# A change to a kernel

A Trainium2 kernel in Tile. Each change is traced through the code before it is run; then its result is given, and at the end why.

## The inputs

From the reference program:

~~~python
D_MODEL = 1024
BATCH = 1
SEQ = 256
DEPTH = 2
HEAD_DIM = 64
N_HEADS = D_MODEL // HEAD_DIM
N_MIXERS = 4
GROUP_HEADS = N_HEADS // N_MIXERS
GROUP_WIDTH = GROUP_HEADS * HEAD_DIM
D_FF = 4 * D_MODEL
NORM_EPS = 1e-6
Q_BLOCK = 128
NEG_INF = -1e30
FORCE = 1e30
TINY = 1e-30
N_BUCKETS = 32
MAX_DISTANCE = 128
N_BIAS_HEADS = 3 * GROUP_HEADS
MOBA_BLOCK = 256
MOBA_TOPK = 3
MOBA_Q_CHUNK = 64
NSA_KV_DIM = HEAD_DIM
CMP_LEN = 32
CMP_STRIDE = 16
CMP_HIDDEN = 256
SLC_LEN = 64
SLC_TOPN = 4
WINDOW = 512
DIFF_HALF = HEAD_DIM // 2
SPLIT_SIZES = ((GROUP_WIDTH,) * 3
               + (GROUP_WIDTH,) * 3
               + (GROUP_WIDTH,)
               + (NSA_KV_DIM,) * 6
               + (3 * GROUP_HEADS,)
               + (GROUP_WIDTH,) * 3)
D_IN = sum(SPLIT_SIZES)
kernel_name = "hybrid_sb_moba_nsa_diff_block"
_drawn_inputs = setup_inputs
def setup_inputs(seed: int = 0) -> dict:
    key = jax.random.key(seed)
    ks = jax.random.split(key, 17)
    f32 = jnp.float32
    def nrm(k, shape, scale):
        return jax.random.normal(k, shape, f32) * scale
    return {
        "x": nrm(ks[0], (BATCH, SEQ, D_MODEL), 1.0),
        "w_in": nrm(ks[1], (DEPTH, D_MODEL, D_IN), D_MODEL ** -0.5),
        "w_out": nrm(ks[2], (DEPTH, D_MODEL, D_MODEL), D_MODEL ** -0.5),
        "w_up": nrm(ks[3], (DEPTH, D_MODEL, D_FF), D_MODEL ** -0.5),
        "w_down": nrm(ks[4], (DEPTH, D_FF, D_MODEL), D_FF ** -0.5),
        "norm_attn": 1.0 + nrm(ks[5], (DEPTH, D_MODEL), 0.05),
        "norm_mlp": 1.0 + nrm(ks[6], (DEPTH, D_MODEL), 0.05),
        "cmp_pos_k": nrm(ks[7], (DEPTH, CMP_LEN, HEAD_DIM), 0.1),
        "cmp_pos_v": nrm(ks[8], (DEPTH, CMP_LEN, HEAD_DIM), 0.1),
        "cmp_k_w1": nrm(ks[9], (DEPTH, CMP_LEN * HEAD_DIM, CMP_HIDDEN), (CMP_LEN * HEAD_DIM) ** -0.5),
        "cmp_k_w2": nrm(ks[10], (DEPTH, CMP_HIDDEN, HEAD_DIM), CMP_HIDDEN ** -0.5),
        "cmp_v_w1": nrm(ks[11], (DEPTH, CMP_LEN * HEAD_DIM, CMP_HIDDEN), (CMP_LEN * HEAD_DIM) ** -0.5),
        "cmp_v_w2": nrm(ks[12], (DEPTH, CMP_HIDDEN, HEAD_DIM), CMP_HIDDEN ** -0.5),
        "diff_lambda": nrm(ks[13], (DEPTH, 4, DIFF_HALF), 0.1),
        "diff_subln": 1.0 + nrm(ks[14], (DEPTH, HEAD_DIM), 0.05),
        "rel_bias": nrm(ks[15], (N_BUCKETS, N_BIAS_HEADS), 0.2),
        "final_norm": 1.0 + nrm(ks[16], (D_MODEL,), 0.05),
    }
def setup_inputs(seed=0):
    import zlib
    import numpy as np
    out = dict(_drawn_inputs(seed))
    spreads = {}
    factors = {'cmp_pos_k': 27.529, 'cmp_pos_v': 3.232, 'diff_lambda': 11.904}
    for name, (base, spread) in spreads.items():
        noise = np.random.default_rng([zlib.crc32(name.encode()), seed]).standard_normal(out[name].shape)
        drawn = base * np.exp(spread * noise) if base else spread * noise
        out[name] = jnp.asarray(drawn.astype(out[name].dtype))
    for name, factor in factors.items():
        out[name] = (out[name] * factor).astype(out[name].dtype)
    return out
~~~

## The kernel

This version passes the check below. Parts that the changes do not touch are left out, as marked.

~~~python
import math
from contextlib import ExitStack
import numpy as np
import concourse.bass as bass
import concourse.tile as tile
from concourse import mybir
from concourse._compat import with_exitstack
F32 = mybir.dt.float32
F32R = mybir.dt.float32r
AF = mybir.ActivationFunctionType
ALU = mybir.AluOpType
PSUM = bass.MemoryType.PSUM
DEPTH = 2
D = 1024
SEQ = 256
D_IN = 2956
EPS = 1e-6
TINY = 1e-30
NEG = -1e30
N_CMP = 15
GROUPS = (("nqk", 512), ("vg", 396), ("sqk", 512), ("dqk", 512), ("v2", 512), ("mqk", 512))
GOFF = {}
_o = 0
for _n, _w in GROUPS:
    GOFF[_n] = _o
    _o += 8 * _w
# ... lines 27 to 29 left out
    col = {n: np.arange(start[i], start[i + 1]) for i, n in enumerate(names)}
# ... lines 31 to 34 left out
C_ID, C_TRI, C_BD, C_MSB, C_S, C_VAL, C_ONE = 0, 128, 256, 384, 640, 656, 658
C_N = 659
# ... lines 37 to 62 left out
def trunk(ctx: ExitStack, tc: tile.TileContext, x, w_in, w_out, w_up, w_down, gains, pos, cw1, cw2,
          lamv, subln, table, fnorm, cst, hot, rows, out, dbg=None):
    nc = tc.nc
    R = lambda ap: ap.bitcast(F32R)
    F = lambda ap: ap.bitcast(F32)
    cp = ctx.enter_context(tc.tile_pool(name="consts", bufs=1))
    wp = ctx.enter_context(tc.tile_pool(name="weights", bufs=1))
    ap = ctx.enter_context(tc.tile_pool(name="acts", bufs=1))
    pp = ctx.enter_context(tc.tile_pool(name="psum", bufs=1, space=PSUM))
    def ps_acc():
        return pp.tile([128, 512], F32, name="acc", tag="acc", bufs=4)
    def ps_att():
        return pp.tile([128, 512], F32, name="att", tag="att", bufs=3)
    def ps_av():
        return pp.tile([128, 512], F32, name="av", tag="av", bufs=1)
    def t2(dt=F32):
        return ap.tile([128, 512], dt, name="t2", tag="t2", bufs=10)
    def small(n, dt=F32):
        return ap.tile([128, n], dt, name=f"sm{n}", tag=f"sm{n}", bufs=8)
    def mm(o, a, b, start, stop):
        nc.tensor.matmul(o, a, b, start=start, stop=stop, skip_group_check=True)
    cnt = [0]
    def evac(o, i):
        cnt[0] += 1
        if cnt[0] % 2:
            nc.scalar.activation(o, i, AF.Copy)
        else:
            nc.vector.tensor_copy(o, i)
    def split(hi, lo, src):
        nc.scalar.activation(hi, src, AF.Copy)
        nc.vector.tensor_sub(lo, src, F(hi))
    nc.scalar.preload_act_table_set("natural_log_exp_and_others")
    xs = cp.tile([128, 2, D], F32, name="xs")
# ... lines 96 to 98 left out
    c = cp.tile([128, C_N], F32, name="cst")
    nc.scalar.dma_start(c, cst)
    gn = cp.tile([128, 2 * DEPTH, 8], F32, name="gains")
    nc.scalar.dma_start(gn, gains)
    ident = c[:, C_ID:C_ID + 128]
    idr = cp.tile([128, 128], F32R, name="idr")
    nc.vector.tensor_copy(idr, ident)
    msb = cp.tile([128, 256], F32R, name="msb")
    nc.vector.tensor_copy(msb, c[:, C_MSB:C_MSB + 256])
    negone = cp.tile([128, 128], F32, name="negone")
    nc.vector.memset(negone, -1.0)
    half = cp.tile([128, 2], F32, name="half")
    nc.vector.memset(half, -0.5)
    onecol = c[:, C_ONE:C_ONE + 1]
    Bt = cp.tile([128, 12, 256], F32, name="Bt")
    Bc = cp.tile([128, 2, 4, 16], F32, name="Bc")
    lam = cp.tile([128, DEPTH], F32, name="lam")
    gsub = cp.tile([128, DEPTH], F32, name="gsub")
    def setup_bias():
        tb = ap.tile([32, 12], F32, name="tb")
# ... lines 119 to 121 left out
        rt = ap.tile([12, 513], F32, name="rt", tag="rt")
# ... lines 123 to 127 left out
        scr = nc.dram_tensor("bias_scratch", (12, 512), F32).ap()
# ... lines 129 to 139 left out
        nc.vector.tensor_copy(Bc[:, 0, :, 0:7], Bt[:, 4:8, 159:256:16])
    def setup_small():
        lv = t2()
        nc.scalar.dma_start(lv[:, :DEPTH * 128], lamv.to_broadcast([128, DEPTH * 128]))
        d = small(4)
        scr = t2()
        for l in range(DEPTH):
            for i in range(2):
                b = l * 128 + i * 64
                nc.vector.scalar_tensor_tensor(scr[:, :32], lv[:, b:b + 32], 1.0, lv[:, b + 32:b + 64],
                                               op0=ALU.mult, op1=ALU.mult, accum_out=d[:, 2 * l + i:2 * l + i + 1])
        e = small(4)
        nc.scalar.activation(e, d, AF.Exp)
        for l in range(DEPTH):
            li = 0.8 - 0.6 * math.exp(-0.3 * l)
            nc.vector.scalar_tensor_tensor(lam[:, l:l + 1], e[:, 2 * l:2 * l + 1], li,
                                           e[:, 2 * l + 1:2 * l + 2], op0=ALU.add, op1=ALU.subtract)
        sl = small(2)
        nc.scalar.dma_start(sl, subln)
        for l in range(DEPTH):
            li = 0.8 - 0.6 * math.exp(-0.3 * l)
            nc.vector.tensor_scalar_mul(gsub[:, l:l + 1], sl[:, l:l + 1], 1.0 - li)
    def wstream(src, n, parts):
        raw = wp.tile([128, 2048], F32, name="wraw", tag="wraw", bufs=3)
        nc.sync.dma_start(raw[:, :n], src)
        m = n // parts
        for i in range(parts):
            hi = wp.tile([128, 1024], F32R, name="whi", tag="whi", bufs=4)
            lo = wp.tile([128, 1024], F32R, name="wlo", tag="wlo", bufs=4)
            split(hi[:, :m], lo[:, :m], raw[:, i * m:(i + 1) * m])
            yield hi, lo
    def make_xT(gi):
        xh = ap.tile([128, 8, 256], F32R, name="xh", tag="xh", bufs=1)
        xl = ap.tile([128, 8, 256], F32R, name="xl", tag="xl", bufs=1)
        for k2 in range(4):
            p = ps_att()
            for kk in range(2):
                for t in range(2):
                    k = 2 * k2 + kk
                    nc.tensor.transpose(p[:, kk * 256 + t * 128:kk * 256 + (t + 1) * 128],
                                        xs[:, t, k * 128:(k + 1) * 128], ident)
            for kk in range(2):
                k = 2 * k2 + kk
                g = gn[:, gi, k:k + 1]
                pk = p[:, kk * 256:(kk + 1) * 256]
                nc.scalar.activation(xh[:, k], pk, AF.Copy, scale=g)
                nc.vector.scalar_tensor_tensor(xl[:, k], pk, g, F(xh[:, k]), op0=ALU.mult, op1=ALU.subtract)
        return xh, xl
    def meansq():
        s4, ms = small(4), small(2)
        for t in range(2):
            for f in range(2):
                nc.scalar.activation(t2(), xs[:, t, f * 512:(f + 1) * 512], AF.Square,
                                     accum_out=s4[:, 2 * t + f:2 * t + f + 1])
        s4 = s4.rearrange("p (t f) -> p t f", t=2)
        nc.vector.tensor_tensor(ms, s4[:, :, 0], s4[:, :, 1], op=ALU.add)
        nc.vector.tensor_scalar(ms, ms, 1.0 / D, EPS, op0=ALU.mult, op1=ALU.add)
        return ms
    def make_rstd():
        ms = meansq()
        r = small(2)
        nc.gpsimd.tensor_tensor(r, ms, half, op=ALU.pow)
        return r
    def proj(l, name, xT):
        n = dict(GROUPS)[name]
        xh, xl = xT
        o = GOFF[name]
        acc = [ps_acc(), ps_acc()]
        k = 0
        for piece in range(2):
            for hi, lo in wstream(w_in[l, :, o + piece * 4 * n:o + (piece + 1) * 4 * n], 4 * n, 2):
                for kk in range(2):
                    wh, wl = hi[:, kk * n:(kk + 1) * n], lo[:, kk * n:(kk + 1) * n]
                    for t in range(2):
                        sl = slice(t * 128, (t + 1) * 128)
                        mm(acc[t][:, :n], xh[:, k, sl], wh, k == 0, False)
                        mm(acc[t][:, :n], xl[:, k, sl], wh, False, False)
                        mm(acc[t][:, :n], xh[:, k, sl], wl, False, k == 7)
                    k += 1
        return acc
    def evac_qk(acc, rstd, qscale=None, w=64):
        nh = 256 // w
        res = []
        if qscale is not None:
            r8 = small(2)
            nc.vector.tensor_scalar_mul(r8, rstd, qscale)
        for t in range(2):
            qk = ap.tile([128, 1536], F32R, name="qk", tag="qk", bufs=4)
            q = qk[:, 0:768].rearrange("p (h i d) -> p h i d", h=nh, i=3)
            if w == 64:
                k = qk[:, 768:1280].rearrange("p (h i d) -> p h i d", h=nh, i=2)
                khi, klo = k[:, :, 0, :], k[:, :, 1, :]
            else:
                k = qk[:, 768:1536].rearrange("p (h i d) -> p h i d", h=nh, i=3)
                khi, klo = k[:, :, 0:2, :], k[:, :, 2, :]
            pq = acc[t][:, 0:256].rearrange("p (h d) -> p h d", h=nh)
            pk = acc[t][:, 256:512].rearrange("p (h d) -> p h d", h=nh)
            dup = lambda a: a.unsqueeze(2).to_broadcast([128, nh, 2, w])
            sk = rstd[:, t:t + 1]
            sq = sk if qscale is None else r8[:, t:t + 1]
            nc.scalar.activation(q[:, :, 0::2, :], dup(pq), AF.Copy, scale=sq)
            nc.scalar.activation(khi, pk if w == 64 else dup(pk), AF.Copy, scale=sk)
            nc.vector.scalar_tensor_tensor(q[:, :, 1, :], pq, sq, F(q[:, :, 0, :]),
                                           op0=ALU.mult, op1=ALU.subtract)
            nc.vector.scalar_tensor_tensor(klo, pk, sk, F(k[:, :, 0, :]), op0=ALU.mult, op1=ALU.subtract)
            res.append(qk)
        return res
    def transposed(qk, c0, c1, m=128):
        p = R(ps_att())
        for i, col in enumerate((c0, c1)):
            for t in range(2):
                nc.tensor.transpose(p[:m, i * 256 + t * 128:i * 256 + (t + 1) * 128], qk[t][:, col:col + m], idr)
        o = ap.tile([128, 2, 256], F32R, name="qt", tag="qt", bufs=11)
        evac(o[:m].rearrange("p a b -> p (a b)"), F(p[:m]))
        return o
    def q_parts(qk, h):
        return transposed(qk, 192 * h, 192 * h + 64)
    def k_parts(qk, h):
        return transposed(qk, 768 + 128 * h, 768 + 128 * (h + 1))
    def soft_scores(p, P, bias, scale, nm, sm):
        nc.vector.tensor_tensor_reduce(out=P, in0=p, in1=bias, scale=-scale, scalar=3e38,
                                       op0=ALU.add, op1=ALU.min, accum_out=nm)
        nc.scalar.activation(P, P, AF.Exp, bias=nm, scale=-1.0, accum_out=sm)
    def pt_blocks(P):
        p = ps_att()
        nc.tensor.transpose(p[:, 0:128], P[:, 256:384], ident)
        nc.tensor.transpose(p[:, 128:256], P[:, 0:128], ident)
        nc.tensor.transpose(p[:, 256:384], P[:, 128:256], ident)
        o = t2()
        evac(o[:, :384], p[:, :384])
        return o
    def av(oT, hh, PT, v0, v1, start, stop):
        o = oT[64 * hh:64 * hh + 64]
        mm(o[:, 0:256], v0, PT[:, 0:256], start, False)
        mm(o[:, 128:256], v1, PT[:, 256:384], False, stop)
    def to_mix(src):
        h = ap.tile([128, 256], F32R, name="mixh", tag="mix", bufs=16)
        lo = ap.tile([128, 256], F32R, name="mixl", tag="mix", bufs=16)
        nc.scalar.activation(h, src, AF.Copy)
        nc.vector.tensor_sub(lo, src, F(h))
        return h, lo
    def softmax_head(qt, kt, bias_h, scale):
        p = ps_att()
        for o, sl, n in ((0, slice(128, 256), 256), (256, slice(0, 128), 128)):
            mm(p[:, o:o + n], qt[:, 0, sl], kt[:, :n], True, False)
            mm(p[:, o:o + n], qt[:, 1, sl], kt[:, :n], False, True)
        P = t2()
        nm, sm = small(2), small(2)
        soft_scores(p[:, 0:256], P[:, 0:256], Bt[:, bias_h, :], scale, nm[:, 1:2], sm[:, 1:2])
        soft_scores(p[:, 256:384], P[:, 256:384], Bt[:, bias_h, 128:256], scale, nm[:, 0:1], sm[:, 0:1])
        return P, sm
    def recip(sm, n):
        r = small(n)
        nc.vector.tensor_scalar_max(r, sm, TINY)
        nc.vector.reciprocal(r, r)
        return r
    def moba(qk, V):
        res = []
        for pr in range(2):
            kts = k_parts(qk, 2 * pr)
            oT = None
            for i in range(2):
                h = 2 * pr + i
                P, sm = softmax_head(q_parts(qk, h), kts[:, i], h, 0.125)
                r = recip(sm, 2)
                nc.vector.tensor_scalar_mul(P[:, 0:256], P[:, 0:256], r[:, 1:2])
                nc.vector.tensor_scalar_mul(P[:, 256:384], P[:, 256:384], r[:, 0:1])
                PT = pt_blocks(P)
                if oT is None:
                    oT = ps_av()
                av(oT, i, PT, V[:, 0, 256 + 64 * h:256 + 64 * h + 64], V[:, 1, 256 + 64 * h:256 + 64 * h + 64],
                   True, True)
            res.append(to_mix(oT[:, :256]))
        return res
    def diff(qk, V, l):
        res = []
        for pr in range(2):
            oT = None
            for i in range(2):
                h = 2 * pr + i
                qt = transposed(qk, 192 * h, 192 * h + 96, 96)
                kt = transposed(qk, 768 + 192 * h, 768 + 192 * h + 96, 96)
                sm, nm = small(4), small(4)
                Ps = []
                for j in range(2):
                    p = ps_att()
                    mm(p[:, 0:256], qt[:96, j, 128:256], kt[:96, j], True, True)
                    mm(p[:, 256:384], qt[:96, j, 0:128], kt[:96, j, 0:128], True, True)
                    P = t2()
                    for t, o, n in ((1, 0, 256), (0, 256, 128)):
                        cc = 2 * j + t
                        soft_scores(p[:, o:o + n], P[:, o:o + n], Bt[:, 8 + h, 256 - n:256], 32 ** -0.5,
                                    nm[:, cc:cc + 1], sm[:, cc:cc + 1])
                    Ps.append(P)
                r = recip(sm, 4)
                nc.vector.tensor_scalar_mul(r[:, 2:4], r[:, 2:4], lam[:, l:l + 1])
                for t, o, n in ((1, 0, 256), (0, 256, 128)):
                    nc.vector.tensor_scalar_mul(Ps[1][:, o:o + n], Ps[1][:, o:o + n], r[:, 2 + t:3 + t])
                    nc.vector.scalar_tensor_tensor(Ps[0][:, o:o + n], Ps[0][:, o:o + n], r[:, t:t + 1],
                                                   Ps[1][:, o:o + n], op0=ALU.mult, op1=ALU.subtract)
                PT = pt_blocks(Ps[0])
                if oT is None:
                    oT = ps_av()
                av(oT, i, PT, V[:, 0, 64 * h:64 * h + 64], V[:, 1, 64 * h:64 * h + 64], True, True)
            sq = t2()
            nc.scalar.activation(sq[:, :256], oT[:, :256], AF.Square)
            mp = ps_att()
            mm(mp[:, :256], c[:, C_BD:C_BD + 128], sq[:, :256], True, True)
            rs = t2()
            nc.vector.tensor_scalar_add(rs[:, :256], mp[:, :256], EPS)
            v, y = rs[:, :256], rs[:, 256:512]
            nc.scalar.activation(y, v, AF.Ln)
            nc.scalar.activation(y, y, AF.Exp, scale=-0.5)
            w = t2()
            nc.vector.tensor_mul(w[:, :256], y, y)
            nc.vector.scalar_tensor_tensor(w[:, :256], w[:, :256], -0.5, v, op0=ALU.mult, op1=ALU.mult)
            nc.vector.scalar_tensor_tensor(y, w[:, :256], 1.5, y, op0=ALU.add, op1=ALU.mult)
            on = t2()
            nc.vector.scalar_tensor_tensor(on[:, :256], oT[:, :256], gsub[:, l:l + 1], y,
                                           op0=ALU.mult, op1=ALU.mult)
            res.append(to_mix(on[:, :256]))
        return res
    def stick(qk, V):
        res = []
        two = lambda a: a.rearrange("p (b c) -> p b c", c=256)[:, :, 0:128]
        for pr in range(2):
            kts = k_parts(qk, 2 * pr)
            oT = None
            for i in range(2):
                h = 2 * pr + i
                qt = q_parts(qk, h)
                p = ps_att()
                for j in range(2):
                    mm(two(p), kts[:, i, 0:128], qt[:, j].rearrange("p (b c) -> p b c", b=2), j == 0, False)
                for j in range(2):
                    mm(p[:, 128:256], kts[:, i, 128:256], qt[:, j, 128:256], False, False)
                mm(p[:, 0:256], idr, msb, False, False)
                a = t2()
                nc.scalar.activation(a[:, :384], p[:, :384], AF.Abs)
                nc.scalar.activation(a[:, :384], a[:, :384], AF.Exp, scale=-1.0)
                nc.scalar.activation(a[:, :384], a[:, :384], AF.Ln, bias=onecol)
                sp = t2()
                nc.vector.scalar_tensor_tensor(sp[:, :384], p[:, :384], 0.0, a[:, :384], op0=ALU.max, op1=ALU.add)
                mm(p[:, 0:384], c[:, C_TRI:C_TRI + 128], sp[:, :384], False, False)
                mm(p[:, 256:384], negone, sp[:, 128:256], False, True)
                A = t2()
                nc.scalar.activation(A[:, :384], p[:, :384], AF.Exp)
                if oT is None:
                    oT = ps_av()
                o = oT[64 * i:64 * i + 64]
                mm(o[:, 0:256].rearrange("p (b c) -> p b c", b=2), V[:, 0, 64 * h:64 * h + 64], two(A), True, False)
                mm(o[:, 128:256], V[:, 1, 64 * h:64 * h + 64], A[:, 128:256], False, True)
            res.append(to_mix(oT[:, :256]))
        return res
    def compress(l, qk):
        XM = []
        pst = ap.tile([128, 2, 16], F32, name="pst", tag="pst", bufs=2)
        nc.scalar.dma_start(pst, pos[l])
        for kv in range(2):
            if kv == 0:
                p = R(ps_att())
                for t in range(4):
                    nc.tensor.transpose(p[:, t * 128:(t + 1) * 128],
                                        qk[t % 2][:, 1024 + 128 * (t // 2):1152 + 128 * (t // 2)], idr)
            xm = ap.tile([128, 16, 2, 16], F32R, name="xm", tag="xm", bufs=2)
            pf = F(p)
            for i in range(2):
                for b in range(2):
                    ps = pf[64 * i:64 * i + 64, kv * 256 + b:kv * 256 + b + 1]
                    src = bass.AP(tensor=ps.tensor, offset=ps.offset, ap=[ps.ap[0], [2, 16], [16, 15]])
                    evac(xm[64 * b:64 * b + 64, :, i, 0:15], src)
            nc.vector.tensor_copy(xm[:, :, 0, 15], pst[:, kv])
            nc.vector.tensor_sub(xm[:, :, 1, 15], pst[:, kv], F(xm[:, :, 0, 15]))
            XM.append(xm)
        Hd = t2()
        for kv in range(2):
            acc = ps_av()
            ic = 0
# ... lines 418 to 430 left out
        H = Hd[:, :64].rearrange("p (a b) -> p a b", b=16)
        G = ap.tile([128, 4, 4, 32], F32, name="G", tag="G", bufs=1)
# ... lines 433 to 447 left out
        w2 = ap.tile([128, 2, 2, 64], F32, name="w2", tag="w2", bufs=2)
        nc.scalar.dma_start(w2, cw2[l])
        w2d = ap.tile([128, 2, 2, 64], F32, name="w2d", tag="w2d", bufs=1)
        for r in range(2):
            nc.vector.tensor_copy(w2d[:, :, r, :], w2[:, 0])
        p = ps_att()
        for hc in range(2):
            mm(p[:, 0:16], w2d[:, hc].rearrange("p a b -> p (a b)"), G[:, hc, 0, 0:16], hc == 0, hc == 1)
        KC = ap.tile([128, 16], F32R, name="KC", tag="KC", bufs=2)
        nc.scalar.activation(KC, p[:, 0:16], AF.Copy)
        nc.vector.tensor_sub(KC[64:128], p[64:128, 0:16], F(KC[64:128]))
        p = ps_att()
        for hc in range(2):
            mm(p[:, 0:64], G[:, 2 + hc].rearrange("p a b -> p (a b)"), w2[:, 1, hc], hc == 0, hc == 1)
        VC = ap.tile([128, 64], F32, name="VC", tag="VC", bufs=2)
        evac(VC, p[:, 0:64])
        return KC, VC
    Pc = cp.tile([128, 2, 4, 32], F32, name="Pc")
    nc.vector.memset(Pc, 0.0)
    def nsa(l, qk, V, gates):
        qts = [q_parts(qk, h) for h in range(4)]
        kt = k_parts(qk, 0)
        KC, VC = compress(l, qk)
        p = ps_att()
        pv = p[:, 0:128].rearrange("p (t h c) -> p t h c", t=2, h=4)
        for t in range(2):
            for h in range(4):
                for i in range(2):
                    mm(pv[:, t, h], qts[h][:, i, t * 128:(t + 1) * 128], KC, i == 0, i == 1)
        S = t2()
        s3 = S[:, 0:128].rearrange("p (a c) -> p a c", c=16)
        nc.vector.tensor_add(S[:, 0:128], p[:, 0:128], Bc.rearrange("p t h c -> p (t h c)"))
        mx, sm = small(8), small(8)
        nc.vector.tensor_reduce(out=mx, in_=s3, op=ALU.max, axis=mybir.AxisListType.X)
        nc.vector.tensor_tensor(s3, s3, mx.unsqueeze(2).to_broadcast([128, 8, 16]), op=ALU.subtract)
# ... lines 483 to 493 left out
        PcT = ap.tile([128, 256], F32, name="PcT", tag="PcT", bufs=2)
        evac(PcT, p[:, 0:256])
        res = []
        for pr in range(2):
            oT = None
            for i in range(2):
                h = 2 * pr + i
                sm, nm = small(4), small(4)
                P = [t2(), t2()]
                for t, n in ((1, 256), (0, 128)):
                    p = ps_att()
                    o = p[:, 0:2 * n].rearrange("p (b c) -> p b c", b=2)
                    for j in range(2):
                        mm(o, qts[h][:, j, t * 128:(t + 1) * 128], kt[:, :, 0:n], j == 0, j == 1)
                    for b in range(2):
                        cc = 2 * t + b
                        d = P[b][:, 0:256] if t else P[b][:, 256:384]
                        soft_scores(o[:, b], d, Bt[:, 4 + h, 256 - n:256], 0.125, nm[:, cc:cc + 1], sm[:, cc:cc + 1])
                r = recip(sm, 4)
# ... lines 513 to 516 left out
                for b in range(2):
                    nc.vector.tensor_scalar_mul(P[b][:, 0:256], P[b][:, 0:256], r[:, 2 + b:3 + b])
                    nc.vector.tensor_scalar_mul(P[b][:, 256:384], P[b][:, 256:384], r[:, b:b + 1])
                    PT = pt_blocks(P[b])
                    av(oT, i, PT, V[:, 0, b * 64:b * 64 + 64], V[:, 1, b * 64:b * 64 + 64], b == 0, False)
                mm(oT[64 * i:64 * i + 64, 0:256], VC[32 * h:32 * h + 32], PcT[32 * h:32 * h + 32], False, True)
            res.append(to_mix(oT[:, :256]))
        return res
    def attention(l, rstd, xT):
        if l == 0:
            setup_bias()
        acc = proj(l, "nqk", xT)
        nqk = evac_qk(acc, rstd)
        if l == 0:
            setup_small()
        acc = proj(l, "vg", xT)
        Vs = ap.tile([128, 2, 256], F32, name="Vs", tag="V", bufs=3)
        Vn = ap.tile([128, 2, 128], F32, name="Vn", tag="Vn", bufs=1)
        gates = ap.tile([128, 2, 12], F32, name="gates", tag="gates", bufs=2)
        for t in range(2):
            nc.scalar.activation(Vs[:, t], acc[t][:, 0:256], AF.Copy, scale=rstd[:, t:t + 1])
            nc.scalar.activation(Vn[:, t], acc[t][:, 256:384], AF.Copy, scale=rstd[:, t:t + 1])
            nc.vector.tensor_scalar_mul(gates[:, t], acc[t][:, 384:396], rstd[:, t:t + 1])
        nc.scalar.activation(gates, gates, AF.Exp, scale=-1.0)
        nc.vector.tensor_scalar_add(gates, gates, 1.0)
        nc.vector.reciprocal(gates, gates)
        mix = {}
        mix["ns"] = nsa(l, nqk, Vn, gates)
        acc = proj(l, "sqk", xT)
        sqk = evac_qk(acc, rstd, qscale=0.125)
        mix["sb"] = stick(sqk, Vs)
        acc = proj(l, "dqk", xT)
        dqk = evac_qk(acc, rstd, w=32)
        acc = proj(l, "v2", xT)
        V2 = ap.tile([128, 2, 512], F32, name="V2", tag="V2", bufs=1)
        for t in range(2):
            nc.scalar.activation(V2[:, t], acc[t], AF.Copy, scale=rstd[:, t:t + 1])
        mix["df"] = diff(dqk, V2, l)
        acc = proj(l, "mqk", xT)
        mqk = evac_qk(acc, rstd)
        mix["mb"] = moba(mqk, V2)
        return mix
    def out_proj(l, mix):
        acc = [[ps_acc() for _ in range(2)] for _ in range(2)]
        order = [("ns", 2), ("sb", 0), ("df", 3), ("mb", 1)]
        for n, (name, idx) in enumerate(order):
            for i, (hi, lo) in enumerate(wstream(w_out[l, idx], 2048, 2)):
                mh, ml = mix[name][i]
                first, last = n == 0 and i == 0, n == 3 and i == 1
                for t in range(2):
                    ts = slice(t * 128, (t + 1) * 128)
                    for f in range(2):
                        fs = slice(f * 512, (f + 1) * 512)
                        mm(acc[t][f], mh[:, ts], hi[:, fs], first, False)
                        mm(acc[t][f], ml[:, ts], hi[:, fs], False, False)
                        mm(acc[t][f], mh[:, ts], lo[:, fs], False, last)
        for t in range(2):
            for f in range(2):
                nc.vector.tensor_add(xs[:, t, f * 512:(f + 1) * 512], acc[t][f], xs[:, t, f * 512:(f + 1) * 512])
    def mlp(l):
        xh, xl = make_xT(2 * l + 1)
        ms = meansq()
        r2 = small(2)
        nc.vector.reciprocal(r2, ms)
        acc = [[ps_acc() for _ in range(2)] for _ in range(2)]
        def up(j):
            p = ps_att()
            for c2, (hi, lo) in enumerate(wstream(w_up[l, j], 2048, 2)):
                o = p[:, c2 * 256:(c2 + 1) * 256]
                for k in range(8):
                    ks = slice(k * 128, (k + 1) * 128)
                    mm(o, hi[:, ks], xh[:, k], c2 == 0 and k == 0, False)
                    mm(o, hi[:, ks], xl[:, k], False, False)
                    mm(o, lo[:, ks], xh[:, k], False, k == 7)
            r, s = t2(), t2()
            nc.scalar.activation(r, p, AF.Relu)
            nc.vector.scalar_tensor_tensor(s, p, 0.0, r, op0=ALU.max, op1=ALU.mult)
            hh, hl = t2(F32R), t2(F32R)
            nc.scalar.activation(hh, s, AF.Copy)
            nc.vector.tensor_sub(hl, s, F(hh))
            return hh, hl
        def down(j, h):
            hh, hl = h
            for c2, (hi, lo) in enumerate(wstream(w_down[l, j], 2048, 2)):
                first, last = j == 0 and c2 == 0, j == 15 and c2 == 1
                for t in range(2):
                    ts = slice(c2 * 256 + t * 128, c2 * 256 + (t + 1) * 128)
                    for f in range(2):
                        fs = slice(f * 512, (f + 1) * 512)
                        mm(acc[t][f], hh[:, ts], hi[:, fs], first, False)
                        mm(acc[t][f], hl[:, ts], hi[:, fs], False, False)
                        mm(acc[t][f], hh[:, ts], lo[:, fs], False, last)
        h = up(0)
        for j in range(16):
            nxt = up(j + 1) if j < 15 else None
            down(j, h)
            h = nxt
        for t in range(2):
            for f in range(2):
                sl = xs[:, t, f * 512:(f + 1) * 512]
                nc.vector.scalar_tensor_tensor(sl, acc[t][f], r2[:, t:t + 1], sl, op0=ALU.mult, op1=ALU.add)
    for l in range(DEPTH):
        xT = make_xT(2 * l)
        rstd = make_rstd()
        mix = attention(l, rstd, xT)
        out_proj(l, mix)
        mlp(l)
    fn = wp.tile([128, 2048], F32, name="wraw", tag="wraw", bufs=3)
    nc.sync.dma_start(fn[:, :D], fnorm.to_broadcast([128, D]))
    rstd = make_rstd()
    ov = out.rearrange("b (t p) d -> p (b t) d", p=128)
    for t in range(2):
        o = wp.tile([128, 2048], F32, name="wraw", tag="wraw", bufs=3)
        nc.vector.scalar_tensor_tensor(o[:, :D], xs[:, t], rstd[:, t:t + 1], fn[:, :D], op0=ALU.mult, op1=ALU.mult)
# ... lines 631 to 633 left out
    col = _columns()
# ... lines 635 to 651 left out
def kernel(**inputs):
# ... lines 653 to 658 left out
    for name, v in layout(inputs):
        v = np.ascontiguousarray(v)
        arrays[f"in_{name}_dram"] = v
        args.append(nc.dram_tensor(f"in_{name}_dram", v.shape, _mybir.dt.from_np(v.dtype),
                                   kind="ExternalInput").ap())
    args.append(nc.dram_tensor("out_0_dram", (1, SEQ, D), _mybir.dt.float32, kind="ExternalOutput").ap())
# ... lines 665 to 669 left out
~~~

## The check

Each version is built for the chip and then run in the instruction-level simulator with its race detector on. The run must end, and the outputs must be finite and agree with the reference within bounds. A version can fail by a data race, a semaphore race, a deadlock, NaN or inf, wrong values, a read of memory that it has not written, or a refusal by the build. The simulator fills memory that was never written with NaN and refuses most reads of bytes that still belong to an earlier tile. Tile gives a tile its slot at its first write; tiles of one tag take their slots in the order in which the code first writes them, while other ready work may be reordered; a deadlock over slots is found when the kernel is built.

## Change 1, to the kernel above

~~~diff
--- before.py
+++ after.py
@@ -18,7 +18,7 @@
 TINY = 1e-30
 NEG = -1e30
 N_CMP = 15
-GROUPS = (("nqk", 512), ("vg", 396), ("sqk", 512), ("dqk", 512), ("v2", 512), ("mqk", 512))
+GROUPS = (("vg", 396), ("nqk", 512), ("sqk", 512), ("dqk", 512), ("v2", 512), ("mqk", 512))
 GOFF = {}
 _o = 0
 for _n, _w in GROUPS:
@@ -107,7 +107,7 @@
     nc.vector.tensor_copy(msb, c[:, C_MSB:C_MSB + 256])
     negone = cp.tile([128, 128], F32, name="negone")
     nc.vector.memset(negone, -1.0)
-    half = cp.tile([128, 2], F32, name="half")
+    half = cp.tile([128, 1], F32, name="half")
     nc.vector.memset(half, -0.5)
     onecol = c[:, C_ONE:C_ONE + 1]
     Bt = cp.tile([128, 12, 256], F32, name="Bt")
@@ -168,94 +168,91 @@
             lo = wp.tile([128, 1024], F32R, name="wlo", tag="wlo", bufs=4)
             split(hi[:, :m], lo[:, :m], raw[:, i * m:(i + 1) * m])
             yield hi, lo
-    def make_xT(gi):
+    def make_xT(gi, src):
         xh = ap.tile([128, 8, 256], F32R, name="xh", tag="xh", bufs=1)
         xl = ap.tile([128, 8, 256], F32R, name="xl", tag="xl", bufs=1)
-        for k2 in range(4):
-            p = ps_att()
-            for kk in range(2):
-                for t in range(2):
-                    k = 2 * k2 + kk
-                    nc.tensor.transpose(p[:, kk * 256 + t * 128:kk * 256 + (t + 1) * 128],
-                                        xs[:, t, k * 128:(k + 1) * 128], ident)
-            for kk in range(2):
-                k = 2 * k2 + kk
-                g = gn[:, gi, k:k + 1]
-                pk = p[:, kk * 256:(kk + 1) * 256]
-                nc.scalar.activation(xh[:, k], pk, AF.Copy, scale=g)
-                nc.vector.scalar_tensor_tensor(xl[:, k], pk, g, F(xh[:, k]), op0=ALU.mult, op1=ALU.subtract)
+        for t in range(2):
+            for k4 in range(2):
+                p = ps_att()
+                for kk in range(4):
+                    k = 4 * k4 + kk
+                    nc.tensor.transpose(p[:, kk * 128:(kk + 1) * 128], src[t][:, k * 128:(k + 1) * 128], ident)
+                for kk in range(4):
+                    k = 4 * k4 + kk
+                    g = gn[:, gi, k:k + 1]
+                    pk = p[:, kk * 128:(kk + 1) * 128]
+                    h, lo = xh[:, k, t * 128:(t + 1) * 128], xl[:, k, t * 128:(t + 1) * 128]
+                    nc.scalar.activation(h, pk, AF.Copy, scale=g)
+                    nc.vector.scalar_tensor_tensor(lo, pk, g, F(h), op0=ALU.mult, op1=ALU.subtract)
         return xh, xl
-    def meansq():
-        s4, ms = small(4), small(2)
-        for t in range(2):
-            for f in range(2):
-                nc.scalar.activation(t2(), xs[:, t, f * 512:(f + 1) * 512], AF.Square,
-                                     accum_out=s4[:, 2 * t + f:2 * t + f + 1])
-        s4 = s4.rearrange("p (t f) -> p t f", t=2)
-        nc.vector.tensor_tensor(ms, s4[:, :, 0], s4[:, :, 1], op=ALU.add)
+    def meansq(t):
+        s2, ms = small(2), small(1)
+        for f in range(2):
+            nc.scalar.activation(t2(), xs[:, t, f * 512:(f + 1) * 512], AF.Square, accum_out=s2[:, f:f + 1])
+        nc.vector.tensor_tensor(ms, s2[:, 0:1], s2[:, 1:2], op=ALU.add)
         nc.vector.tensor_scalar(ms, ms, 1.0 / D, EPS, op0=ALU.mult, op1=ALU.add)
         return ms
-    def make_rstd():
-        ms = meansq()
-        r = small(2)
+    def make_rstd(t):
+        ms = meansq(t)
+        r = small(1)
         nc.gpsimd.tensor_tensor(r, ms, half, op=ALU.pow)
         return r
-    def proj(l, name, xT):
+    def normed():
+        res = []
+        for t in range(2):
+            r = make_rstd(t)
+            xn = ap.tile([128, D], F32, name="xn", tag="xn", bufs=2)
+            nc.vector.tensor_scalar_mul(xn, xs[:, t], r)
+            res.append(xn)
+        return res
+    def wgroup(l, name):
         n = dict(GROUPS)[name]
-        xh, xl = xT
         o = GOFF[name]
-        acc = [ps_acc(), ps_acc()]
         k = 0
         for piece in range(2):
             for hi, lo in wstream(w_in[l, :, o + piece * 4 * n:o + (piece + 1) * 4 * n], 4 * n, 2):
                 for kk in range(2):
-                    wh, wl = hi[:, kk * n:(kk + 1) * n], lo[:, kk * n:(kk + 1) * n]
-                    for t in range(2):
-                        sl = slice(t * 128, (t + 1) * 128)
-                        mm(acc[t][:, :n], xh[:, k, sl], wh, k == 0, False)
-                        mm(acc[t][:, :n], xl[:, k, sl], wh, False, False)
-                        mm(acc[t][:, :n], xh[:, k, sl], wl, False, k == 7)
+                    yield k, hi[:, kk * n:(kk + 1) * n], lo[:, kk * n:(kk + 1) * n]
                     k += 1
+    def proj_tok(l, name, xT):
+        n = dict(GROUPS)[name]
+        xh, xl = xT
+        acc = [ps_acc(), ps_acc()]
+        ws = list(wgroup(l, name))
+        for k, wh, wl in ws:
+            for t in range(2):
+                sl = slice(t * 128, (t + 1) * 128)
+                mm(acc[t][:, :n], xh[:, k, sl], wh, k == 0, False)
+                mm(acc[t][:, :n], xl[:, k, sl], wh, False, False)
+                mm(acc[t][:, :n], xh[:, k, sl], wl, False, k == 7)
         return acc
-    def evac_qk(acc, rstd, qscale=None, w=64):
-        nh = 256 // w
-        res = []
-        if qscale is not None:
-            r8 = small(2)
-            nc.vector.tensor_scalar_mul(r8, rstd, qscale)
-        for t in range(2):
-            qk = ap.tile([128, 1536], F32R, name="qk", tag="qk", bufs=4)
-            q = qk[:, 0:768].rearrange("p (h i d) -> p h i d", h=nh, i=3)
-            if w == 64:
-                k = qk[:, 768:1280].rearrange("p (h i d) -> p h i d", h=nh, i=2)
-                khi, klo = k[:, :, 0, :], k[:, :, 1, :]
-            else:
-                k = qk[:, 768:1536].rearrange("p (h i d) -> p h i d", h=nh, i=3)
-                khi, klo = k[:, :, 0:2, :], k[:, :, 2, :]
-            pq = acc[t][:, 0:256].rearrange("p (h d) -> p h d", h=nh)
-            pk = acc[t][:, 256:512].rearrange("p (h d) -> p h d", h=nh)
-            dup = lambda a: a.unsqueeze(2).to_broadcast([128, nh, 2, w])
-            sk = rstd[:, t:t + 1]
-            sq = sk if qscale is None else r8[:, t:t + 1]
-            nc.scalar.activation(q[:, :, 0::2, :], dup(pq), AF.Copy, scale=sq)
-            nc.scalar.activation(khi, pk if w == 64 else dup(pk), AF.Copy, scale=sk)
-            nc.vector.scalar_tensor_tensor(q[:, :, 1, :], pq, sq, F(q[:, :, 0, :]),
-                                           op0=ALU.mult, op1=ALU.subtract)
-            nc.vector.scalar_tensor_tensor(klo, pk, sk, F(k[:, :, 0, :]), op0=ALU.mult, op1=ALU.subtract)
-            res.append(qk)
-        return res
-    def transposed(qk, c0, c1, m=128):
-        p = R(ps_att())
-        for i, col in enumerate((c0, c1)):
-            for t in range(2):
-                nc.tensor.transpose(p[:m, i * 256 + t * 128:i * 256 + (t + 1) * 128], qk[t][:, col:col + m], idr)
-        o = ap.tile([128, 2, 256], F32R, name="qt", tag="qt", bufs=11)
-        evac(o[:m].rearrange("p a b -> p (a b)"), F(p[:m]))
-        return o
-    def q_parts(qk, h):
-        return transposed(qk, 192 * h, 192 * h + 64)
-    def k_parts(qk, h):
-        return transposed(qk, 768 + 128 * h, 768 + 128 * (h + 1))
+    def proj_cols(l, name, xT):
+        xh, xl = xT
+        acc = [ps_acc(), ps_acc()]
+        for k, wh, wl in wgroup(l, name):
+            for b in range(4):
+                o = acc[b // 2][:, (b % 2) * 256:(b % 2 + 1) * 256]
+                bs = slice(b * 128, (b + 1) * 128)
+                mm(o, wh[:, bs], xh[:, k], k == 0 and b % 2 == 0, False)
+                mm(o, wh[:, bs], xl[:, k], False, False)
+                mm(o, wl[:, bs], xh[:, k], False, k == 7)
+        return acc
+    def parts(p, scale=None):
+        h = ap.tile([128, 2, 256], F32R, name="qth", tag="qt", bufs=14)
+        lo = ap.tile([128, 2, 256], F32R, name="qtl", tag="qt", bufs=14)
+        hf, lf = (a.rearrange("p a b -> p (a b)") for a in (h, lo))
+        if scale is None:
+            split(hf, lf, p)
+        else:
+            nc.scalar.activation(hf, p, AF.Copy, scale=scale)
+            nc.vector.scalar_tensor_tensor(lf, p, scale, F(hf), op0=ALU.mult, op1=ALU.subtract)
+        return h, lo
+    def mm3(o, a, b, start=True, stop=True):
+        mm(o, a[0], b[0], start, False)
+        mm(o, a[0], b[1], False, False)
+        mm(o, a[1], b[0], False, stop)
+    def view(pr, f):
+        return f(pr[0]), f(pr[1])
     def soft_scores(p, P, bias, scale, nm, sm):
         nc.vector.tensor_tensor_reduce(out=P, in0=p, in1=bias, scale=-scale, scalar=3e38,
                                        op0=ALU.add, op1=ALU.min, accum_out=nm)
@@ -278,11 +275,10 @@
         nc.scalar.activation(h, src, AF.Copy)
         nc.vector.tensor_sub(lo, src, F(h))
         return h, lo
-    def softmax_head(qt, kt, bias_h, scale):
+    def softmax_head(q, k, bias_h, scale):
         p = ps_att()
         for o, sl, n in ((0, slice(128, 256), 256), (256, slice(0, 128), 128)):
-            mm(p[:, o:o + n], qt[:, 0, sl], kt[:, :n], True, False)
-            mm(p[:, o:o + n], qt[:, 1, sl], kt[:, :n], False, True)
+            mm3(p[:, o:o + n], view(q, lambda a: a[:, sl]), view(k, lambda a: a[:, :n]))
         P = t2()
         nm, sm = small(2), small(2)
         soft_scores(p[:, 0:256], P[:, 0:256], Bt[:, bias_h, :], scale, nm[:, 1:2], sm[:, 1:2])
@@ -293,14 +289,17 @@
         nc.vector.tensor_scalar_max(r, sm, TINY)
         nc.vector.reciprocal(r, r)
         return r
-    def moba(qk, V):
+    def head(pr, h, w=64):
+        n = 128 // w
+        r = slice(w * (h % n), w * (h % n) + w)
+        return view(pr, lambda a: a[r, h // n])
+    def moba(q, k, V):
         res = []
         for pr in range(2):
-            kts = k_parts(qk, 2 * pr)
             oT = None
             for i in range(2):
                 h = 2 * pr + i
-                P, sm = softmax_head(q_parts(qk, h), kts[:, i], h, 0.125)
+                P, sm = softmax_head(head(q, h), head(k, h), h, 0.125)
                 r = recip(sm, 2)
                 nc.vector.tensor_scalar_mul(P[:, 0:256], P[:, 0:256], r[:, 1:2])
                 nc.vector.tensor_scalar_mul(P[:, 256:384], P[:, 256:384], r[:, 0:1])
@@ -311,25 +310,17 @@
                    True, True)
             res.append(to_mix(oT[:, :256]))
         return res
-    def diff(qk, V, l):
+    def diff(q, k, V, l):
         res = []
         for pr in range(2):
             oT = None
             for i in range(2):
                 h = 2 * pr + i
-                qt = transposed(qk, 192 * h, 192 * h + 96, 96)
-                kt = transposed(qk, 768 + 192 * h, 768 + 192 * h + 96, 96)
                 sm, nm = small(4), small(4)
                 Ps = []
                 for j in range(2):
-                    p = ps_att()
-                    mm(p[:, 0:256], qt[:96, j, 128:256], kt[:96, j], True, True)
-                    mm(p[:, 256:384], qt[:96, j, 0:128], kt[:96, j, 0:128], True, True)
-                    P = t2()
-                    for t, o, n in ((1, 0, 256), (0, 256, 128)):
-                        cc = 2 * j + t
-                        soft_scores(p[:, o:o + n], P[:, o:o + n], Bt[:, 8 + h, 256 - n:256], 32 ** -0.5,
-                                    nm[:, cc:cc + 1], sm[:, cc:cc + 1])
+                    P, sj = softmax_head(head(q, 2 * h + j, 32), head(k, 2 * h + j, 32), 8 + h, 32 ** -0.5)
+                    nc.vector.tensor_copy(sm[:, 2 * j:2 * j + 2], sj)
                     Ps.append(P)
                 r = recip(sm, 4)
                 nc.vector.tensor_scalar_mul(r[:, 2:4], r[:, 2:4], lam[:, l:l + 1])
@@ -359,20 +350,18 @@
                                            op0=ALU.mult, op1=ALU.mult)
             res.append(to_mix(on[:, :256]))
         return res
-    def stick(qk, V):
+    def stick(q, k, V):
         res = []
         two = lambda a: a.rearrange("p (b c) -> p b c", c=256)[:, :, 0:128]
         for pr in range(2):
-            kts = k_parts(qk, 2 * pr)
             oT = None
             for i in range(2):
                 h = 2 * pr + i
-                qt = q_parts(qk, h)
+                qh, kh = head(q, h), head(k, h)
                 p = ps_att()
-                for j in range(2):
-                    mm(two(p), kts[:, i, 0:128], qt[:, j].rearrange("p (b c) -> p b c", b=2), j == 0, False)
-                for j in range(2):
-                    mm(p[:, 128:256], kts[:, i, 128:256], qt[:, j, 128:256], False, False)
+                mm3(two(p), view(kh, lambda a: a[:, 0:128]),
+                    view(qh, lambda a: a.rearrange("p (b c) -> p b c", b=2)), True, False)
+                mm3(p[:, 128:256], view(kh, lambda a: a[:, 128:256]), view(qh, lambda a: a[:, 128:256]), False, False)
                 mm(p[:, 0:256], idr, msb, False, False)
                 a = t2()
                 nc.scalar.activation(a[:, :384], p[:, :384], AF.Abs)
@@ -391,25 +380,20 @@
                 mm(o[:, 128:256], V[:, 1, 64 * h:64 * h + 64], A[:, 128:256], False, True)
             res.append(to_mix(oT[:, :256]))
         return res
-    def compress(l, qk):
+    def compress(l, pc):
         XM = []
+        XF = ap.tile([128, 2, 16, 16], F32, name="XF", tag="t2", bufs=10)
         pst = ap.tile([128, 2, 16], F32, name="pst", tag="pst", bufs=2)
         nc.scalar.dma_start(pst, pos[l])
         for kv in range(2):
-            if kv == 0:
-                p = R(ps_att())
-                for t in range(4):
-                    nc.tensor.transpose(p[:, t * 128:(t + 1) * 128],
-                                        qk[t % 2][:, 1024 + 128 * (t // 2):1152 + 128 * (t // 2)], idr)
             xm = ap.tile([128, 16, 2, 16], F32R, name="xm", tag="xm", bufs=2)
-            pf = F(p)
-            for i in range(2):
-                for b in range(2):
-                    ps = pf[64 * i:64 * i + 64, kv * 256 + b:kv * 256 + b + 1]
-                    src = bass.AP(tensor=ps.tensor, offset=ps.offset, ap=[ps.ap[0], [2, 16], [16, 15]])
-                    evac(xm[64 * b:64 * b + 64, :, i, 0:15], src)
-            nc.vector.tensor_copy(xm[:, :, 0, 15], pst[:, kv])
-            nc.vector.tensor_sub(xm[:, :, 1, 15], pst[:, kv], F(xm[:, :, 0, 15]))
+            for b in range(2):
+                ps = pc[64 * kv:64 * kv + 64, b:b + 1]
+                src = bass.AP(tensor=ps.tensor, offset=ps.offset, ap=[ps.ap[0], [2, 16], [16, 15]])
+                xf = XF[64 * b:64 * b + 64, kv, :, 0:15]
+                evac(xf, src)
+            nc.vector.tensor_copy(XF[:, kv, :, 15], pst[:, kv])
+            split(xm[:, :, 0, :], xm[:, :, 1, :], XF[:, kv])
             XM.append(xm)
         Hd = t2()
         for kv in range(2):
@@ -453,9 +437,9 @@
         p = ps_att()
         for hc in range(2):
             mm(p[:, 0:16], w2d[:, hc].rearrange("p a b -> p (a b)"), G[:, hc, 0, 0:16], hc == 0, hc == 1)
-        KC = ap.tile([128, 16], F32R, name="KC", tag="KC", bufs=2)
-        nc.scalar.activation(KC, p[:, 0:16], AF.Copy)
-        nc.vector.tensor_sub(KC[64:128], p[64:128, 0:16], F(KC[64:128]))
+        KC = (ap.tile([128, 16], F32R, name="KCh", tag="KC", bufs=4),
+              ap.tile([128, 16], F32R, name="KCl", tag="KC", bufs=4))
+        split(KC[0], KC[1], p[:, 0:16])
         p = ps_att()
         for hc in range(2):
             mm(p[:, 0:64], G[:, 2 + hc].rearrange("p a b -> p (a b)"), w2[:, 1, hc], hc == 0, hc == 1)
@@ -464,16 +448,21 @@
         return KC, VC
     Pc = cp.tile([128, 2, 4, 32], F32, name="Pc")
     nc.vector.memset(Pc, 0.0)
-    def nsa(l, qk, V, gates):
-        qts = [q_parts(qk, h) for h in range(4)]
-        kt = k_parts(qk, 0)
-        KC, VC = compress(l, qk)
+    def nsa(l, q, kp, V, gates):
+        k = (ap.tile([128, 2, 256], F32R, name="nkh", tag="qt", bufs=14),
+             ap.tile([128, 2, 256], F32R, name="nkl", tag="qt", bufs=14))
+        for b in range(2):
+            r, o = slice(64 * b, 64 * b + 64), slice(64 - 64 * b, 128 - 64 * b)
+            split(k[0][r, b], k[1][r, b], kp[r, 0:256])
+            nc.scalar.activation(k[0][o, b], F(k[0][r, b]), AF.Copy)
+            nc.vector.tensor_copy(k[1][o, b], F(k[1][r, b]))
+        KC, VC = compress(l, kp[:, 256:512])
         p = ps_att()
         pv = p[:, 0:128].rearrange("p (t h c) -> p t h c", t=2, h=4)
         for t in range(2):
             for h in range(4):
-                for i in range(2):
-                    mm(pv[:, t, h], qts[h][:, i, t * 128:(t + 1) * 128], KC, i == 0, i == 1)
+                r = slice(64 * (h % 2), 64 * (h % 2) + 64)
+                mm3(pv[:, t, h], view(head(q, h), lambda a: a[:, t * 128:(t + 1) * 128]), view(KC, lambda a: a[r]))
         S = t2()
         s3 = S[:, 0:128].rearrange("p (a c) -> p a c", c=16)
         nc.vector.tensor_add(S[:, 0:128], p[:, 0:128], Bc.rearrange("p t h c -> p (t h c)"))
@@ -503,8 +492,9 @@
                 for t, n in ((1, 256), (0, 128)):
                     p = ps_att()
                     o = p[:, 0:2 * n].rearrange("p (b c) -> p b c", b=2)
-                    for j in range(2):
-                        mm(o, qts[h][:, j, t * 128:(t + 1) * 128], kt[:, :, 0:n], j == 0, j == 1)
+                    rr = slice(64 * i, 64 * i + 64)
+                    mm3(o, view(head(q, h), lambda a: a[:, t * 128:(t + 1) * 128]),
+                        view(k, lambda a: a[rr, :, 0:n]))
                     for b in range(2):
                         cc = 2 * t + b
                         d = P[b][:, 0:256] if t else P[b][:, 256:384]
@@ -522,39 +512,35 @@
                 mm(oT[64 * i:64 * i + 64, 0:256], VC[32 * h:32 * h + 32], PcT[32 * h:32 * h + 32], False, True)
             res.append(to_mix(oT[:, :256]))
         return res
-    def attention(l, rstd, xT):
+    def attention(l, xT):
+        acc = proj_tok(l, "vg", xT)
         if l == 0:
             setup_bias()
-        acc = proj(l, "nqk", xT)
-        nqk = evac_qk(acc, rstd)
-        if l == 0:
-            setup_small()
-        acc = proj(l, "vg", xT)
-        Vs = ap.tile([128, 2, 256], F32, name="Vs", tag="V", bufs=3)
+        Vs = ap.tile([128, 2, 256], F32, name="Vs", tag="V", bufs=1)
         Vn = ap.tile([128, 2, 128], F32, name="Vn", tag="Vn", bufs=1)
         gates = ap.tile([128, 2, 12], F32, name="gates", tag="gates", bufs=2)
         for t in range(2):
-            nc.scalar.activation(Vs[:, t], acc[t][:, 0:256], AF.Copy, scale=rstd[:, t:t + 1])
-            nc.scalar.activation(Vn[:, t], acc[t][:, 256:384], AF.Copy, scale=rstd[:, t:t + 1])
-            nc.vector.tensor_scalar_mul(gates[:, t], acc[t][:, 384:396], rstd[:, t:t + 1])
-        nc.scalar.activation(gates, gates, AF.Exp, scale=-1.0)
+            nc.scalar.activation(Vs[:, t], acc[t][:, 0:256], AF.Copy)
+            nc.vector.tensor_copy(Vn[:, t], acc[t][:, 256:384])
+            nc.scalar.activation(gates[:, t], acc[t][:, 384:396], AF.Exp, scale=-1.0)
         nc.vector.tensor_scalar_add(gates, gates, 1.0)
         nc.vector.reciprocal(gates, gates)
         mix = {}
-        mix["ns"] = nsa(l, nqk, Vn, gates)
-        acc = proj(l, "sqk", xT)
-        sqk = evac_qk(acc, rstd, qscale=0.125)
-        mix["sb"] = stick(sqk, Vs)
-        acc = proj(l, "dqk", xT)
-        dqk = evac_qk(acc, rstd, w=32)
-        acc = proj(l, "v2", xT)
+        acc = proj_cols(l, "nqk", xT)
+        mix["ns"] = nsa(l, parts(acc[0]), acc[1], Vn, gates)
+        if l == 0:
+            setup_small()
+        acc = proj_cols(l, "sqk", xT)
+        mix["sb"] = stick(parts(acc[0], 0.125), parts(acc[1]), Vs)
+        acc = proj_cols(l, "dqk", xT)
+        dq, dk = parts(acc[0]), parts(acc[1])
+        acc = proj_tok(l, "v2", xT)
         V2 = ap.tile([128, 2, 512], F32, name="V2", tag="V2", bufs=1)
         for t in range(2):
-            nc.scalar.activation(V2[:, t], acc[t], AF.Copy, scale=rstd[:, t:t + 1])
-        mix["df"] = diff(dqk, V2, l)
-        acc = proj(l, "mqk", xT)
-        mqk = evac_qk(acc, rstd)
-        mix["mb"] = moba(mqk, V2)
+            evac(V2[:, t], acc[t])
+        mix["df"] = diff(dq, dk, V2, l)
+        acc = proj_cols(l, "mqk", xT)
+        mix["mb"] = moba(parts(acc[0]), parts(acc[1]), V2)
         return mix
     def out_proj(l, mix):
         acc = [[ps_acc() for _ in range(2)] for _ in range(2)]
@@ -574,10 +560,10 @@
             for f in range(2):
                 nc.vector.tensor_add(xs[:, t, f * 512:(f + 1) * 512], acc[t][f], xs[:, t, f * 512:(f + 1) * 512])
     def mlp(l):
-        xh, xl = make_xT(2 * l + 1)
-        ms = meansq()
-        r2 = small(2)
-        nc.vector.reciprocal(r2, ms)
+        xh, xl = make_xT(2 * l + 1, [xs[:, t] for t in range(2)])
+        r2 = [small(1), small(1)]
+        for t in range(2):
+            nc.vector.reciprocal(r2[t], meansq(t))
         acc = [[ps_acc() for _ in range(2)] for _ in range(2)]
         def up(j):
             p = ps_att()
@@ -614,20 +600,17 @@
         for t in range(2):
             for f in range(2):
                 sl = xs[:, t, f * 512:(f + 1) * 512]
-                nc.vector.scalar_tensor_tensor(sl, acc[t][f], r2[:, t:t + 1], sl, op0=ALU.mult, op1=ALU.add)
+                nc.vector.scalar_tensor_tensor(sl, acc[t][f], r2[t], sl, op0=ALU.mult, op1=ALU.add)
     for l in range(DEPTH):
-        xT = make_xT(2 * l)
-        rstd = make_rstd()
-        mix = attention(l, rstd, xT)
+        mix = attention(l, make_xT(2 * l, normed()))
         out_proj(l, mix)
         mlp(l)
     fn = wp.tile([128, 2048], F32, name="wraw", tag="wraw", bufs=3)
     nc.sync.dma_start(fn[:, :D], fnorm.to_broadcast([128, D]))
-    rstd = make_rstd()
     ov = out.rearrange("b (t p) d -> p (b t) d", p=128)
     for t in range(2):
         o = wp.tile([128, 2048], F32, name="wraw", tag="wraw", bufs=3)
-        nc.vector.scalar_tensor_tensor(o[:, :D], xs[:, t], rstd[:, t:t + 1], fn[:, :D], op0=ALU.mult, op1=ALU.mult)
+        nc.vector.scalar_tensor_tensor(o[:, :D], xs[:, t], make_rstd(t), fn[:, :D], op0=ALU.mult, op1=ALU.mult)
         nc.sync.dma_start(ov[:, t], o[:, :D])
 def layout(inputs):
     a = {k: np.asarray(v) for k, v in inputs.items()}
~~~

### Trace

1. The diff, hunk by hunk.
- `GROUPS`: "vg" moves before "nqk"; the `GOFF` offsets follow.
- `half` becomes [128, 1].
- `make_xT` takes `src`, and one "att" bank holds four k-chunks of one t. `meansq` and `make_rstd` work per t (tags sm1, sm2). `normed` adds tag "xn". `wgroup`, `proj_tok` (with `list(...)`), `proj_cols`, `parts` (tag "qt", bufs=14), `mm3` and `view` are new. Tag "qk" and the q/k transposes go.
- `softmax_head`, `head`, `moba`, `diff`, `stick`: `mm3` on partition slices of width 64 or 32.
- `compress`: `XF` under tag "t2", read from an "acc" bank; `KC` becomes a pair.
- `nsa`: the k pair under "qt", copied to both partition halves; scores through `mm3`.
- `attention`: new order, tag "V" bufs=1.
- `mlp` and the tail: `r2` and `make_rstd` per t.

2. `GROUPS`. The new offsets are vg 0, nqk 3168, sqk 7264. The widths give 396 + 5·512 = 2956 = `D_IN`. Whether `layout` and `_columns` pack the weights from `GROUPS` lies in lines left out.

3. `normed` and `make_xT`. `ms`, `half` and `r` are all [128, 1], so the GpSimd `pow` has matching SBUF operands. Two `xn` tiles fit `bufs=2`, and both are released after the 16 transposes. For t=0, k4=0 the bank receives k=0..3 in columns 0..511. The last trip, t=1, k4=1, writes `xh[:, 7, 128:256]`. All 8×256 columns of `xh` and `xl` are written before any matmul reads them.

4. Weight slots in `proj_tok`. Does `ws = list(wgroup(l, name))` keep more weight tiles alive than there are slots? `wgroup` runs 2 pieces, and each calls `wstream(..., 4 * n, 2)` with 2 parts. That makes 4 `hi` and 4 `lo` tiles and 2 `raw` tiles. The tags are `tag="whi", bufs=4`, `tag="wlo", bufs=4` and `tag="wraw", bufs=3`. For "vg", m = 1584 // 2 = 792 ≤ 1024. Tile 0 serves k=0,1, tile 2 serves k=4,5 and tile 3 serves k=6,7. All four splits are traced before the first matmul, and they need exactly 4 slots per tag.

5. Are those 4 slots free without the matmuls that follow the list? At layer 0, "vg", nothing precedes them. At "v2" the earlier holders are the "dqk" weights, whose readers are the `proj_cols` matmuls, traced earlier and independent of the list. At layer 1, "vg", the holders are `down(15)` and `up(15)` weights, also read earlier. Each `raw` is released by its own splits. With 4 of 4 slots the list forms no cycle.

6. "acc" slots (bufs=4). "vg" takes 2, which the copies into `Vs`, `Vn` and `gates` release. "nqk" takes 2: `acc[0]` is released by `parts` and `acc[1]` by the k splits and the `XF` copies. "dqk" is evacuated by `parts` before "v2" is written. `Vs` with bufs=1 is released after `stick` of layer 0, before "vg" of layer 1 needs it.

7. "qt" slots (14). Per layer: nsa 2 + 2, stick 4, diff 4, moba 4, so 16 tiles. The 15th and 16th (moba k) wait for earlier "qt" tiles to be released, such as those of nsa, whose readers are all earlier. Each tile is 2 KiB per partition. SBUF loses "qk" (4 × 6 KiB) and 4 KiB of "V", and gains 8 KiB of "xn" and 6 KiB of "qt", a net fall of about 14 KiB.

8. Written-bits in `proj_cols`. The start flag is `k == 0 and b % 2 == 0`. At k=0, b=0 starts bank `acc[0]` and writes columns 0..255 on 128 partitions. Then b=1 writes columns 256..511 without start, finds the bits clear and overwrites. b=2 and b=3 repeat this on `acc[1]`. For k=1..7 every write adds. The Trainium skill, PSUM — Partial Sum Buffer, states that this idiom holds: one start per bank and quadrant, disjoint columns. In `softmax_head` the second `mm3` starts only after the first group has finished, so clearing the bits loses no data.

9. Layouts. `parts` gives [128, 2, 256], where block b holds features 128b..128b+127. `head(pr, h)` takes partitions 64(h%2).. of block h//2, and q and k share the slice. With w=32, index 2h+j picks feature 64h+32j, which is half j of head h; h=3, j=1 gives block 1, partitions 96..127. The same skill page family allows row starts at 0/32/64/96, and the passing `VC[32 * h:32 * h + 32]` reaches 96 with both operands alike. `sj` holds [t0, t1], so `sm[:, 2j+t]` keeps its old meaning.

10. `nsa` k and `compress`. `kp[r, 0:256]` holds key type b on partitions 64b..; the copies fill `k[·][o, b]`, so all four half-blocks are written. `pc` holds the two compression inputs on partitions 64·kv, and the largest column read is 1 + 30 + 224 = 255. `XF` is 2 KiB like `t2`, and columns 0..14 and 15 are written on all partitions before `split`. `w2d` duplicates `w2[:, 0]`, so `KC[r]` is valid on either half.

11. Row tiles into one bank. In `nsa`, `p = ps_att()` is one bank and `pv[:, t, h]` is 16 columns of it on all 128 partitions. Before the change the operands spanned 128 partitions. Now `r = slice(64 * (h % 2), ...)` puts h=0 on rows 0..63 (columns 0..15), h=1 on rows 64..127 (columns 16..31), h=2 on rows 0..63, and so on up to t=1, h=3 (columns 112..127). The last matmul of h=0 and the first of h=1 are neighbours on TensorE with no data dependence. Tile gives two TensorE instructions on one tile queue order only. The PSUM page states that different row tiles may not access one bank at the same time, that software must synchronise them, and that such writes raise a collision. The tensor-engine page shows matmuls of different row groups overlapping in time. No wait and no separate PSUM tile lies between h and h+1, so seven unordered row-tile switches write one bank in layer 0.

12. Other banks. In `softmax_head` and the later `nsa` loop each `p` is fresh and uses one row slice. In `stick` the 64-row matmuls are followed by `mm(p[:, 0:256], idr, msb, ...)` on 128 rows, which overlaps their rows; this is a lesser suspicion and comes after `nsa`.

13. Weighing. The slot counts close at build (steps 4 to 7), the tightest being 4 of 4 for "whi" and "wlo". The first fault met is step 11: alternating 64-row tiles writing one "att" bank in the first `nsa` call, on every schedule, since matmuls into one bank of one tile keep program order and no wait lies between them. The race detector is forecast to report it as a PSUM bank conflict. A refusal at build of the 32-row operands ranks below it.

Verdict before the run: it fails with a data race (chance of passing: 22 in 100).

### Result

The version failed with a data race.

~~~text
PsumBankConflict: PSUM bank conflict (core 0): PE WRITE(att_580) and the earlier PE WRITE(att_580) both use PSUM bank 0, partitions 0-31, and nothing orders them: the earlier instruction is PE instruction #304 and engine PE is only synchronized with PE instructions through #289. PSUM collision: two Tensor Engine matmuls from different row tiles (stationary operands at SBUF partitions 0 and 64, tiling mode 64x128) write the same PSUM bank quadrant (partitions 0-127 and 0-127) without ordering. The PE array runs different row tiles of one tiling mode concurrently; on trn2 this is NRT error 1004 (PSUM_COLLISION) at 4 or more fp32 columns per matmul and silently wrong sums at 1-2 columns.
Prior Instruction I-583 :  PE Matmult out=[dt.float32@att_580_set:[[512, 128], [1, 16]]] in=[dt.float32r@KCh_571_set:[[16, 64], [1, 16]], dt.float32r@qtl_399_set:[[512, 64], [1, 128]]] start_tensor_calc=False stop_tensor_calc=True tile_size=(64, 128) tile_position=(0, 0) 
Current Instruction I-584 :  PE Matmult out=[dt.float32@att_580_set+16:[[512, 128], [1, 16]]] in=[dt.float32r@KCh_571_set+1024:[[16, 64], [1, 16]], dt.float32r@qth_398_set+32768:[[512, 64], [1, 128]]] start_tensor_calc=True stop_tensor_calc=False tile_size=(64, 128) tile_position=(64, 0) 
~~~

## Trying a fix

Step 11 found this fault. I-583 is head 0's last matmul, rows 0, columns 0 to 15 of `att_580`; I-584 is head 1's first, rows 64, columns 16 to 31. The repair gives each row tile its own bank; queue order remains sufficient within each.

~~~diff
--- before.py
+++ after.py
@@ -458,13 +458,17 @@
             nc.vector.tensor_copy(k[1][o, b], F(k[1][r, b]))
         KC, VC = compress(l, kp[:, 256:512])
-        p = ps_att()
-        pv = p[:, 0:128].rearrange("p (t h c) -> p t h c", t=2, h=4)
+        p, po = ps_att(), ps_att()
         for t in range(2):
             for h in range(4):
                 r = slice(64 * (h % 2), 64 * (h % 2) + 64)
-                mm3(pv[:, t, h], view(head(q, h), lambda a: a[:, t * 128:(t + 1) * 128]), view(KC, lambda a: a[r]))
+                cs = slice((2 * t + h // 2) * 16, (2 * t + h // 2 + 1) * 16)
+                mm3((p, po)[h % 2][:, cs], view(head(q, h), lambda a: a[:, t * 128:(t + 1) * 128]),
+                    view(KC, lambda a: a[r]))
         S = t2()
         s3 = S[:, 0:128].rearrange("p (a c) -> p a c", c=16)
-        nc.vector.tensor_add(S[:, 0:128], p[:, 0:128], Bc.rearrange("p t h c -> p (t h c)"))
+        s4 = S[:, 0:128].rearrange("p (a i c) -> p a i c", i=2, c=16)
+        b4 = Bc.rearrange("p t h c -> p (t h c)").rearrange("p (a i c) -> p a i c", i=2, c=16)
+        for i, pi in enumerate((p, po)):
+            nc.vector.tensor_add(s4[:, :, i], pi[:, 0:64].rearrange("p (a c) -> p a c", c=16), b4[:, :, i])
         mx, sm = small(8), small(8)
         nc.vector.tensor_reduce(out=mx, in_=s3, op=ALU.max, axis=mybir.AxisListType.X)
~~~

Even heads now write `p` and odd heads `po`, so each bank sees one row tile. The two additions restore the old columns of `S`: chunk (2t + h // 2) and parity i give 16(4t + h). Two of three "att" slots are held until those additions, which depend on nothing later. The other printed row slices each use a fresh bank. What remains is a second fault that the first one hid, in `stick`'s mixed row counts or in left-out lines. Chance of passing: 77 in 100.

The patched version passed the check.

The run confirms that the fault is gone and that no second one follows, though the patched version was not run on a chip. The patch cures it: each bank gets one row tile, and no wait is added between matmuls. It gives up one more "att" slot and a second addition. The forecast says "The other printed row slices each use a fresh bank", but `VC[32 * h:32 * h + 32]` writes `oT`, which `av` has already written.

## Why change 1 failed

The rule that decides, from the Trainium skill, PSUM — Partial Sum Buffer: different row tiles of one tiling mode must not write one bank × quadrant at once, and software must order them. In the passing kernel this loop used 128-partition operands, a single row tile, so queue order was enough. The fault is real on a chip: that page reports error 1004 from 4 fp32 columns per matmul, and these write 16.

The trace in hindsight. The forecast of the trace was right. Step 11 decided it, and its seven switches among eight groups recount. The "net fall of about 14 KiB" of step 7 recounts: `Vs` is [128, 2, 256] fp32, 2 KiB a slot, so "V" frees 4 KiB as stated, and 24 + 4 − 8 − 6 = 14 holds. Step 5 is false in its holders at layer 1, "vg": `mlp` traces `up(15)` before `down(14)`, so the last four tiles of "whi" and of "wlo" are those of `down(14)` and `down(15)`; their readers are also traced earlier, so its conclusion stands. Step 2 left the weight packing to left-out lines. The build completed, which settles the slot counts of steps 4 to 7 and the 32-row refusal of step 13. The `stick` lines doubted in step 12 stand unchanged in the patched version without a report.

To carry over. When a change narrows matmul operands to partition slices of 64 or 32, list for each PSUM tile the start partition and the row count of every matmul that writes it. Two different row tiles of one tiling mode that write one bank × quadrant with no wait between them can collide; order them with a wait, give each its own PSUM tile, or contract over all 128 partitions.
